# A change to a kernel

A Trainium2 kernel in Tile for eight cores. Each change is traced through the code before it is run; then its result is given, and at the end why.

## The inputs

From the reference program:

~~~python
D_MODEL = 1024
BATCH = 1
SEQ = 512
DEPTH = 2
GRID_W = 64
CTX_LEN = 256
ROPE_THETA = 10000.0
NORM_EPS = 1e-6
SUBLN_EPS = 1e-5
LN_EPS = 1e-5
Q_BLOCK = 128
A_GROUPS = 8
A_WIDTH = D_MODEL // 2
A_GROUP_DIM = A_WIDTH // A_GROUPS
A_CHUNK = 128
B_HEADS = 4
B_HEAD_DIM = 64
B_V_DIM = 2 * B_HEAD_DIM
B_WIDTH = B_HEADS * B_V_DIM
B_QK = B_HEADS * 2 * B_HEAD_DIM
EVEN_IN = 3 * A_WIDTH + 2 * B_QK + 2 * B_WIDTH
EVEN_MIX = A_WIDTH + B_WIDTH
EVEN_SPLITS = (A_WIDTH, 2 * A_WIDTH, 3 * A_WIDTH, 3 * A_WIDTH + B_QK,
               3 * A_WIDTH + 2 * B_QK, 3 * A_WIDTH + 2 * B_QK + B_WIDTH)
C_HEADS = 8
C_NOPE = 128
C_ROPE = 64
C_V = 128
C_Q_RANK = 256
C_KV_RANK = 128
C_WIDTH = C_HEADS * C_V
ODD_IN = C_Q_RANK + C_KV_RANK + C_ROPE + C_WIDTH
ODD_SPLITS = (C_Q_RANK, C_Q_RANK + C_KV_RANK, C_Q_RANK + C_KV_RANK + C_ROPE)
N_EVEN = (DEPTH + 1) // 2
N_ODD = DEPTH // 2
kernel_name = 'hybrid_gmlp_diffattn_mla_prefix_dit'
F32 = jnp.float32
~~~

The reference program's inputs, by name, type and shape, before any split over the cores:

~~~text
x: bfloat16 [1, 512, 1024]
c: bfloat16 [1, 1024]
ctx: bfloat16 [1, 256, 1024]
c_ctx: bfloat16 [1024]
norm_w: bfloat16 [2, 1024]
ada_w: bfloat16 [2, 1024, 3072]
ada_b: bfloat16 [2, 3072]
even_w_in: bfloat16 [1, 1024, 3584]
a_ws: bfloat16 [1, 8, 128, 128]
a_bs: bfloat16 [1, 8, 128]
a_ln_w: bfloat16 [1, 512]
a_ln_b: bfloat16 [1, 512]
b_lq1: bfloat16 [1, 64]
b_lk1: bfloat16 [1, 64]
b_lq2: bfloat16 [1, 64]
b_lk2: bfloat16 [1, 64]
b_subln_w: bfloat16 [1, 128]
even_w_out: bfloat16 [1, 1024, 1024]
odd_w_in: bfloat16 [1, 1024, 1472]
c_q_norm_w: bfloat16 [1, 256]
c_wq_b: bfloat16 [1, 256, 1536]
c_kv_norm_w: bfloat16 [1, 128]
c_wkv_b: bfloat16 [1, 128, 2048]
odd_w_out: bfloat16 [1, 1024, 1024]
final_w: bfloat16 [1024]
~~~

## The kernel

This version passes the check below. Parts that the changes do not touch are left out, as marked.

~~~python
import math
import numpy as np
import concourse.bass as bass
from concourse import mybir
from concourse.libnrt import PhysicalAddress, get_dma_mask_from_physical, logical_to_physical_core_id
BF = mybir.dt.bfloat16
FH = mybir.dt.float16
F32 = mybir.dt.float32
ACT = mybir.ActivationFunctionType
OP = mybir.AluOpType
AX = mybir.AxisListType
GROUPS = [list(range(8))]
CORES = ("core_a", "core_b", "hbm")
PAIRS = ("core_a", "core_b")
P = 128
LAM_INIT = 0.8 - 0.6 * math.exp(-0.3 * 0)
# ... lines 17 to 82 left out
def kernel(tc, ins, outs):
# ... lines 84 to 92 left out
    def after(dma, inst):
        tc.add_manual_dep(dma.ins, inst.ins.name,
                          mybir.DependencyInfo(mybir.DependencyClass.Sync, mybir.DependencyReason.DATA),
                          reason="paced load")
    from contextlib import ExitStack
    with ExitStack() as st:
        sb = st.enter_context(tc.sbuf_pool(name="sb", bufs=1))
        wk = st.enter_context(tc.sbuf_pool(name="wk", bufs=2))
        pbig = st.enter_context(tc.psum_pool(name="pbig", bufs=2))
        pacc = st.enter_context(tc.psum_pool(name="pacc", bufs=2))
        ptr = st.enter_context(tc.psum_pool(name="ptr", bufs=1))
        pts = st.enter_context(tc.psum_pool(name="pts", bufs=1))
        st.enter_context(tc.manual_schedule(engines={E.PE, E.Activation, E.DVE, E.Pool, E.SP}))
        def big(name, shape=(P, 2, 512), dt=F32):
            return pbig.tile(list(shape), dt, name=name, tag="big")
        def acc(name, shape=(P, 512), dt=F32):
            return pacc.tile(list(shape), dt, name=name, tag="acc")
        turn = [0]
        def trp(name, shape, dt=F32):
            n = int(np.prod(shape[1:])) * mybir.dt.size(dt)
            turn[0] ^= 1
            if turn[0] or n > 1536:
                turn[0] = 1
                return ptr.tile(list(shape), dt, name=name, tag="tr")
            return pts.tile(list(shape), dt, name=name, tag="ts")
        dz = sb.tile([P, P], BF, name="dz")
        def warm(n, out):
            for _ in range(n):
                nc.tensor.matmul(out, dz[:], dz[:], start=True, stop=True)
        def tile(name, shape, dt=F32, tag=None):
            return sb.tile(list(shape), dt, name=name, tag=tag or name)
        mm = nc.tensor.matmul
        V, A, G = nc.vector, nc.scalar, nc.gpsimd
# ... lines 126 to 131 left out
        cmat = tile("cmat", [P, 2 * P], FH)
        A.dma_start(out=cmat[:], in_=c_mat[:, 0:2 * P])
        rowsA = tile("rowsA", [22, P], BF)
        A.dma_start(out=rowsA[0:16, :], in_=ins["norm_w"].rearrange("l (b c) -> (l b) c", c=P))
        A.dma_start(out=rowsA[16:22, :], in_=ins["ada_b"].rearrange("l (b c) -> (l b) c", c=P))
        xt = tile("xt", [P, 3, 1024], BF, "xt")
        xl_v = ins["x"][0].rearrange("(f t p) d -> p f t d", f=2, p=P)
        xc_v = ins["ctx"][0].rearrange("(f p) d -> p f d", p=P)
# ... lines 140 to 148 stand in the diff
        W = {}
        def load_seg(nm):
            W[nm] = tile("W_" + nm, [P, 8, P], BF)
            return nc.sync.dma_start(out=W[nm][:], in_=wv[:, :, SRC[nm], bass.ds(hb, 1), :].rearrange("p k h c -> p k (h c)"))
        chalf = tile("chalf", [P, 224])
        cm2 = tile("cm2", [P, 3 * P], FH)
        rowsB = tile("rowsB", [13, P], BF)
        aws = tile("aws", [P, 2, P], BF)
        bs2 = tile("bs2", [2, P], BF)
        lnb = tile("lnb", [P, P], BF)
        lv = tile("lv", [1, 4, 64], BF)
        for i, nm in enumerate(["b_lq1", "b_lk1", "b_lq2", "b_lk2"]):
            G.dma_start(out=lv[:, i, :], in_=ins[nm][:, :])
        mhalf = tile("mhalf", [P, 4])
        G.memset(mhalf[:], -0.5)
        ones = tile("ones", [P, P], BF)
        G.memset(ones[:], 1.0)
        hones = tile("hones", [P, P], BF)
        G.memset(hones[:], 0.5)
        eps6 = tile("eps6", [P, 1])
        G.memset(eps6[:], 1e-6)
        one1 = tile("one1", [1, P])
        G.memset(one1[:], 1.0)
        idh = cmat[:, 0:P]
        roth = cmat[:, P:2 * P]
        sel2 = cm2[0:2, 0:P]
        idb = tile("idb", [P, P], BF)
        G.tensor_copy(idb[:], idh)
        idf = tile("idf", [P, P])
        G.tensor_copy(idf[:], idh)
        def rsqrt_ms(out, ss, n, eps):
            w = ss.shape[-1]
            G.tensor_scalar(out=out, in0=ss, scalar1=1.0 / n, scalar2=eps, op0=OP.mult, op1=OP.add)
            G.tensor_tensor(out=out, in0=out, in1=mhalf[0:ss.shape[0], 0:w], op=OP.pow)
        lp = tile("lp", [1, 2, 64])
        G.dma_start(out=rowsB[0:1, :], in_=ins["b_subln_w"][:, :])
        G.dma_start(out=rowsB[1:2, :], in_=ins["a_ln_w"][:, :])
        G.dma_start(out=rowsB[2:4, :], in_=ins["c_q_norm_w"][0].rearrange("(b c) -> b c", c=P))
        G.dma_start(out=rowsB[4:5, :], in_=ins["c_kv_norm_w"][:, :])
        G.dma_start(out=rowsB[5:13, :], in_=ins["final_w"].rearrange("(b c) -> b c", c=P))
        G.dma_start(out=bs2[:], in_=ins["a_bs"][0])
        condf = tile("condf", [P, 2, 8])
        V.tensor_copy(condf[:], cond[:])
        cth = tile("cth", [P, 2, 8])
        A.activation(out=cth[:], in_=condf[:], func=ACT.Tanh, scale=0.5)
        V.scalar_tensor_tensor(out=condf[:], in0=cth[:], scalar=1.0, in1=condf[:], op0=OP.add, op1=OP.mult)
        sc = tile("sc", [P, 8, 2], FH)
        V.tensor_scalar(out=sc[:], in0=condf[:].rearrange("p c k -> p k c"), scalar1=0.5, scalar2=None, op0=OP.mult)
# ... lines 197 to 202 stand in the diff
        nlam1 = tile("nlam1", [1, 1])
        V.tensor_tensor(out=nlam1[:], in0=le[:, 1:2], in1=le[:, 0:1], op=OP.subtract)
        V.tensor_scalar(out=nlam1[:], in0=nlam1[:], scalar1=-LAM_INIT, scalar2=None, op0=OP.add)
        def ada_mm(w, layer, n=0):
            pmt = trp("pm%d" % layer, (P, 136)) if layer == 0 else acc("pm1", (P, 136))
            pm = pmt[:, 0:6].rearrange("p (a b) -> p a b", a=3)
            warm(n, pmt[:, 8:136])
            for j in range(3):
                for k in range(8):
                    mm(pm[:, j, :], w[:, k, j * P:(j + 1) * P], sc[:, k, :], start=(k == 0), stop=(k == 7))
            return pm
        nlam = tile("nlam", [P, 1])
        def ada_mine(pm, layer):
            mine = tile("mine%d" % layer, [P, 3, 2])
# ... lines 217 to 222 stand in the diff
        V.tensor_copy(vcA[:], vr[:])
        lps = acc("lps", (P, 1))
# ... lines 225 to 255 stand in the diff
        nc.sync.dma_start(out=chalf[:], in_=c_half[bass.ds(half, 1), :, :].rearrange("a p c -> p (a c)"))
        load_seg("q")
        load_seg("av")
        load_seg("au")
# ... lines 260 to 272 stand in the diff
        for i, tb in enumerate([cosT, sinT]):
            G.tensor_tensor(out=tb[:], in0=chalf[:, 72 * i:72 * i + 4].unsqueeze(2).to_broadcast([P, 4, 64]),
                            in1=chalf[:, 72 * i + 8:72 * i + 72].unsqueeze(1).to_broadcast([P, 4, 64]), op=OP.mult)
# ... lines 276 to 284 stand in the diff
        xm = tile("xm", [P, 8, 384], FH)
# ... lines 286 to 291 stand in the diff
        for k in range(8):
            if k < 6:
                A.activation(out=xm[:, k, 256:384], in_=xB[:, k, :], func=ACT.Identity, scale=s0[:, k, 1:2], bias=m0[:, k, 1:2])
# ... lines 295 to 301 stand in the diff
                mm(ps, W[seg][:, k, :], xm[:, k, :], start=(k == 0), stop=(k == 7))
        def rope_rest(seg, ps, dst):
            pre = wk.tile([P, 256], FH, name="pre", tag="pre")
            A.copy(pre[:], ps[:, 0:256])
            A.copy(dst[:, 256:384], ps[:, 256:384])
            t1 = wk.tile([P, 256], F32, name="t1", tag="t1")
            V.tensor_tensor(out=t1[:], in0=ps[:, 0:256], in1=cosF, op=OP.mult)
            pr = acc("pr_" + seg, (P, 256))
            mm(pr[:], roth, pre[:], start=True, stop=True)
            t2 = wk.tile([P, 256], F32, name="t2", tag="t2")
            V.tensor_tensor(out=t2[:], in0=pr[:], in1=sinF, op=OP.mult)
            return V.tensor_tensor(out=dst[:, 0:256], in0=t1[:], in1=t2[:], op=OP.add)
# ... lines 314 to 327 stand in the diff
        for t in range(3):
            for k in range(8):
                mm(ps[:, t, :], xm[:, k, t * P:(t + 1) * P], W["av"][:, k, :], start=(k == 0), stop=(k == 7))
        for t in range(3):
            A.activation(out=gv[:, t, :], in_=ps[:, t, :], func=ACT.Gelu, accum_out=st_[:, 0, t:t + 1])
        for t in range(3):
            j2 = wk.tile([P, P], F32, name="j2", tag="j2")
            V.scalar_tensor_tensor(out=j2[:], in0=gv[:, t, :], scalar=1.0, in1=gv[:, t, :], op0=OP.mult, op1=OP.mult,
                                   accum_out=st_[:, 1, t:t + 1])
# ... lines 337 to 339 left out
        xo_c = ins["ctx"][0].rearrange("(f s j) d -> s f j d", f=2, s=8)
        for f in range(2):
            nc.sync.dma_start(out=xown[48 * f:48 * f + 32, :], in_=xo_l[bass.ds(pid, 1), f, :, :].rearrange("s j d -> (s j) d"))
            nc.sync.dma_start(out=xown[48 * f + 32:48 * f + 48, :], in_=xo_c[bass.ds(pid, 1), f, :, :].rearrange("s j d -> (s j) d"))
        ckr = tile("ckr", [P, 2, 96])
# ... lines 345 to 351 stand in the diff
        sendA = tile("sendA", [P, 8, 48], BF)
        recA = tile("recA", [P, 8, 48], BF)
        recB = tile("recB", [P, 8, 48], BF)
        ev1 = tile("ev1", [P, 8, 3, 2])
# ... lines 356 to 360 left out
        def at_s(t, hfs=(0, 1), ms_=(0, 1)):
            if t not in S0:
                S0[t] = [big("S"), big("S")]
            for m in ms_:
                for hf in hfs:
                    ql = qT[64 * m:64 * m + 64, t * P:(t + 1) * P]
                    lo, hi = (0, 384) if t < 2 else (256, 384)
                    mm(S0[t][m][:, hf, 0:hi - lo], ql, kT[hf][64 * m:64 * m + 64, lo:hi], start=True, stop=True)
        nm8s = {}
        def at_max(t, m):
            n = 384 if t < 2 else 128
            nm = wk.tile([P, 1], F32, name="nm", tag="nm", bufs=4)
            V.reduce_max(out=nm[:], in_=S0[t][m][:, :, 0:n], axis=AX.XY, negate=True)
            nm8 = wk.tile([P, 1], F32, name="nm8", tag="nm8", bufs=4)
            V.tensor_scalar(out=nm8[:], in0=nm[:], scalar1=0.125, scalar2=None, op0=OP.mult)
            nm8s[t, m] = nm8
        def at_exp(t, m):
            n = 384 if t < 2 else 128
            if m == 0:
                sm[t] = wk.tile([P, 2], F32, name="sm", tag="sm")
            e = wk.tile([P, 2, 384], BF, name="e%d" % m, tag="e%d" % m)
            A.activation(out=e[:, :, 0:n], in_=S0[t][m][:, :, 0:n], func=ACT.Exp, scale=0.125, bias=nm8s[t, m][:],
                         accum_out=sm[t][:, m:m + 1])
            es[t, m] = e
        D0 = {}
        def at_diag(t):
            rc = wk.tile([P, 2], F32, name="rc", tag="rc")
            V.reciprocal(rc[:], sm[t][:])
            D = wk.tile([P, 2, P], BF, name="D", tag="D")
            V.tensor_scalar(out=D[:, 0, :], in0=idb[:], scalar1=rc[:, 0:1], scalar2=None, op0=OP.mult)
            V.tensor_scalar(out=D[:, 1, :], in0=idb[:], scalar1=rc[:, 1:2], scalar2=nlam[:], op0=OP.mult, op1=OP.mult)
            D0[t] = D
        pTs = {}
        def at_tr(t):
            pTs[t] = wk.tile([P, 2, 3, P], BF, name="pT", tag="pT")
            hn = 3 if t < 2 else 1
            for hf in range(2):
                tp = acc("pTp", (P, 3, P))
                for i in range(hn):
                    for m in range(2):
                        mm(tp[:, i, :], es[t, m][:, hf, i * P:(i + 1) * P], D0[t][:, m, :], start=(m == 0), stop=(m == 1))
                A.copy(pTs[t][:, hf, 0:hn, :], tp[:, 0:hn, :])
        def at_o(t):
            O = trp("O", (P, P))
            n = 3 if t < 2 else 1
            for hf in range(2):
                for i in range(n):
                    mm(O[:], pTs[t][:, hf, i, :], Vt[hf][:, i if t < 2 else 2, :], start=(hf == 0 and i == 0), stop=(hf == 1 and i == n - 1))
            Ot[t] = O
        post = {}
        def at_post(t, hold=None):
            if hold is not False:
                O = Ot[t]
                so = wk.tile([P, 1], F32, name="so", tag="so")
                j2 = wk.tile([P, P], F32, name="j2", tag="j2")
                A.activation(out=j2[:], in_=O[:], func=ACT.Square, accum_out=so[:])
                ro = wk.tile([P, 1], F32, name="ro", tag="ro")
                rsqrt_ms(ro[:], so[:], 128.0, 1e-5)
                post[t] = (O, ro)
                if hold:
                    return None
            O, ro = post[t]
            on = wk.tile([P, P], FH, name="on", tag="on")
            V.tensor_scalar(out=on[:], in0=O[:], scalar1=ro[:], scalar2=None, op0=OP.mult)
            op_ = acc("onT", (P, P), FH)
            nc.tensor.transpose(op_[:], on[:], idh)
            return V.scalar_tensor_tensor(out=send_cols(sendB, t), in0=tok_cols(op_[:], t), scalar=wsub[:],
                                          in1=tok_cols(zg[:, t * P:(t + 1) * P], t), op0=OP.mult, op1=OP.mult)
        def pair_send(cc, sem, dst, src):
            for arm in tc.SwitchCoreId([E.Pool], n=256):
                rank = arm.logical % 8
                pa = PhysicalAddress.from_phys(logical_to_physical_core_id(arm.logical - rank + (rank ^ 1), arm.node_id_4), node_id=arm.node_id_4)
                cc.remote_dma(dst, src, remote_sem=sem, pid=pa.pnc, routing_id=pa.rid,
                              dma_engine_mask=get_dma_mask_from_physical(arm.pa.phys, pa.phys))
        with tc.collective(replica_groups=GROUPS, shared_outs=[kT[1][:], Vt[1][:], stall[:]], sems=3) as cc:
            rk, rv, r = cc.sems
            pair_send(cc, rk, kT[1][:], kT[0][:])
            at_s(0, hfs=(0,))
            ps_au = trp("ps_au", (P, 384))
            proj(ps_au[:], "au")
            gu = tile("gu", [P, 384])
            A.activation(out=gu[:], in_=ps_au[:], func=ACT.Gelu)
            A.preload_act_table_set("exp_and_others")
            inc = cc.remote_dma_broadcast_einops(stall[:], st_[:].rearrange("p a b -> p (a b)"), remote_sem=r, repeat="R p f -> S p R f")
            cc.wait_inc(rk, 16, acquire=[kT[1][:]])
# ... lines 446 to 548 stand in the diff
            xoT = tile("xoT", [P, 8, 96], BF)
            A.copy(xoT[:], xop[:])
            A.preload_act_table_set("natural_log_exp_and_others")
            def expand(name, src, dt=F32, eng=G):
                t = tile(name, [P, 8, 2, 48], dt)
                for f in range(2):
# ... lines 555 to 569 stand in the diff
        nc.sync.dma_start(out=wq[:], in_=ins["c_wq_b"][0].rearrange("(k p) c -> p k c", p=P))
        W1z = tile("W1z", [P, 8, 1024], BF)
# ... lines 572 to 591 stand in the diff
        ms = pts.tile([P, 96], F32, name="ms", tag="ts")
# ... lines 593 to 599 stand in the diff
        for k in range(8):
            down(k, t1h[:, k, :], k == 0, False)
        for q in range(4):
            sl = slice(2 * q, 2 * q + 2)
            V.tensor_tensor(out=h1[:, sl, :], in0=Hq[q][:], in1=g0e[:, sl, :], op=OP.mult)
            (G if q < 2 else V).tensor_tensor(out=h1[:, sl, :], in0=h1[:, sl, :], in1=xoT[:, sl, :], op=OP.add)
            A.activation(out=hsq[:, sl, :], in_=h1[:, sl, :], func=ACT.Square)
            for bb in (2 * q, 2 * q + 1):
                mm(ms[:], ones[:], hsq[:, bb, :], start=(bb == 0), stop=(bb == 7))
        tab = tile("tab", [P, 4, 2, 2, 32])
        for f in range(2):
            for u in range(2):
                G.tensor_tensor(out=tab[:, :, u, f, :], in0=chalf[:, 144 + 4 * f:148 + 4 * f].unsqueeze(2).to_broadcast([P, 4, 32]),
                                in1=chalf[:, 152 + 32 * u:184 + 32 * u].unsqueeze(1).to_broadcast([P, 4, 32]), op=OP.mult)
        wqr = tile("wqr", [P, 2, P], BF)
        G.tensor_copy(wqr[:, :, 0:64], wq[:, :, 128:192])
        wsrc = wq[:, :, 128:192].rearrange("p k (s a b) -> p k s a b", s=2, a=2)
        wdst = wqr[:, :, 64:128].rearrange("p k (s a b) -> p k s a b", s=2, a=2)
        for a in range(2):
            G.tensor_copy(wdst[:, :, :, a, :], wsrc[:, :, :, 1 - a, :])
        for q in range(2):
            V.tensor_tensor(out=h1s[:, 4 * q:4 * q + 4, :], in0=h1[:, 4 * q:4 * q + 4, :], in1=s1e[:, 4 * q:4 * q + 4, :], op=OP.mult)
        lnv = tile("lnv", [P, 96])
        A.activation(out=lnv[:], in_=ms[:], func=ACT.Ln, scale=1.0 / 1024, bias=eps6[:])
        rs = tile("rs", [P, 96])
        A.activation(out=rs[:], in_=lnv[:], func=ACT.Exp, scale=-0.5)
# ... lines 626 to 632 left out
        A.activation(out=dsq[:], in_=dn[:, 0:3, :], func=ACT.Square)
# ... lines 634 to 643 left out
        A.activation(out=lnd[:], in_=msd[:], func=ACT.Ln, scale=1.0 / 128, bias=eps6[:])
        rd = tile("rd", [P, 2, 96])
        A.activation(out=rd[:], in_=lnd[:], func=ACT.Exp, scale=-0.5)
# ... lines 647 to 649 left out
        V.tensor_tensor(out=k1t[:], in0=krp[:], in1=ckr[:], op=OP.mult)
        V.tensor_tensor(out=skv[:, 1, :], in0=k1t[:, 0, :], in1=k1t[:, 1, :], op=OP.add)
        V.scalar_tensor_tensor(out=skv[:, 0, :], in0=dn[:, 0, :], scalar=vcB[:, 4:5], in1=rd[:, 0, :], op0=OP.mult, op1=OP.mult)
        for k in range(2):
            gate_q = V.scalar_tensor_tensor(out=sq[:, k, :, :], in0=dn[:, 1 + k, :].rearrange("p (f j) -> p f j", f=2)[:, :, 0:32],
                                            scalar=vcB[:, 2 + k:3 + k], in1=rd[:, 1, :].rearrange("p (f j) -> p f j", f=2)[:, :, 0:32],
                                            op0=OP.mult, op1=OP.mult)
        A.preload_act_table_set("exp_and_others")
        Wo1 = tile("Wo1", [P, 8, 1024], BF, "xt")
        wo1v = ins["odd_w_out"][0].rearrange("(k p) c -> p k c", p=P)
        for i in range(4):
            d = nc.sync.dma_start(out=Wo1[:, 2 * i:2 * i + 2, :], in_=wo1v[:, 2 * i:2 * i + 2, :])
            if i == 0:
                after(d, gate_q)
        KV = tile("KV", [P, 2, 8, 96], FH)
        CQ = tile("CQ", [P, 2, 8, 64], FH)
        with tc.collective(replica_groups=GROUPS, shared_outs=[KV[:], CQ[:]], sems=2) as cc:
            ra, rb = cc.sems
            inc = cc.remote_dma_broadcast_einops(KV[:], skv[:], remote_sem=ra, repeat="R p a c -> S p a R c")
            inc2 = cc.remote_dma_broadcast_einops(CQ[:], sq[:].rearrange("p a f j -> p a (f j)"), remote_sem=rb, repeat="R p a c -> S p a R c")
            cc.wait_inc(ra, inc, acquire=[KV[:]])
            cc.wait_inc(rb, inc2, acquire=[CQ[:]])
# ... lines 672 to 688 stand in the diff
        kn = tile("kn", [P, 2, 384], FH)
        kp = big("kp")
        for j in range(2):
            mm(kp[:, j, 0:384], wkv[:, 0:P], ckvT[:, 384 * j:384 * j + 384], start=True, stop=True)
        A.copy(kn[:, 0, :], kp[:, 0, 0:384])
# ... lines 694 to 707 stand in the diff
        rO = tile("rO", [P, 8, 64], BF)
        S1, e1, sm1 = {}, {}, {}
        def l1_s(t):
            S1[t] = big("S1")
            for j in range(2):
                mm(S1[t][:, j, 0:384], qn[:, t * P:(t + 1) * P], kn[:, j, :], start=True, stop=False)
                mm(S1[t][:, j, 0:384], qr[:, t * P:(t + 1) * P], krT[:, 384 * j:384 * j + 384], start=False, stop=True)
        nm1 = {}
        def l1_max(t):
            nm = wk.tile([P, 1], F32, name="nm", tag="nm", bufs=4)
            V.reduce_max(out=nm[:], in_=S1[t][:, :, 0:384], axis=AX.XY, negate=True)
            nm8 = wk.tile([P, 1], F32, name="nm8", tag="nm8", bufs=4)
            V.tensor_scalar(out=nm8[:], in0=nm[:], scalar1=isq, scalar2=None, op0=OP.mult)
            nm1[t] = nm8
        def l1_exp(t):
            e = wk.tile([P, 2, 384], BF, name="e0", tag="e0")
            sm1[t] = wk.tile([P, 1], F32, name="sm1", tag="sm1")
            A.activation(out=e[:], in_=S1[t][:, :, 0:384], func=ACT.Exp, scale=isq, bias=nm1[t][:], accum_out=sm1[t][:])
            e1[t] = e
        D1, p1 = {}, {}
        def l1_diag(t):
            rc = wk.tile([P, 1], F32, name="rc1", tag="rc1")
            V.reciprocal(rc[:], sm1[t][:])
            D1[t] = wk.tile([P, P], FH, name="D1", tag="D1")
            V.tensor_scalar(out=D1[t][:], in0=idh, scalar1=rc[:], scalar2=None, op0=OP.mult)
        tps = {}
        def l1_tr(t):
            for hf in range(2):
                tps[hf] = acc("pTp", (P, 3, P))
                for i in range(3):
                    mm(tps[hf][:, i, :], e1[t][:, hf, i * P:(i + 1) * P], D1[t][:], start=True, stop=True)
        def l1_ev(t):
            p1[t] = wk.tile([P, 2, 3, P], BF, name="pT", tag="pT")
# ... lines 741 to 755 stand in the diff
            for j in range(3):
# ... lines 757 to 764 stand in the diff
        l1_max(2)
        l1_s(3)
        l1_ev(0)
        l1_exp(2)
        l1_o(0)
# ... lines 770 to 786 stand in the diff
            (r,) = cc.sems
            inc = cc.remote_dma_broadcast_einops(rO[:], sO[:], remote_sem=r, rearrange="R p S f -> S p R f")
            H2 = [acc("H2a", (P, 4, 64)), acc("H2b", (P, 4, 64))]
            warm(24, H2[0][:].rearrange("p a b -> p (a b)")[:, 0:P])
            cc.wait_inc(r, inc, acquire=[rO[:]])
        og = tile("og", [P, 8, 64], BF)
        for q in range(2):
            V.scalar_tensor_tensor(out=og[:, 4 * q:4 * q + 4, :], in0=rO[:, 4 * q:4 * q + 4, :], scalar=0.5,
                                   in1=zs[:, 4 * q:4 * q + 4, :], op0=OP.mult, op1=OP.mult)
# ... lines 796 to 799 left out
        ss2p = pts.tile([64, 1], F32, name="ss2p", tag="ts")
        fT = [big("fT0", (P, 4, P)), big("fT1", (P, 4, P))]
        for b in range(8):
            for i in range(8):
                mm(H2[b // 4][:, b % 4, :], Wo1[:, i, b * P:(b + 1) * P], og[:, i, :], start=(i == 0), stop=(i == 7))
        for q in range(2):
            sl = slice(4 * q, 4 * q + 4)
            V.tensor_tensor(out=h2[:, sl, :], in0=H2[q][:], in1=m1[:, 16 + 4 * q:20 + 4 * q, 0:1].to_broadcast([P, 4, 64]), op=OP.mult)
# ... lines 808 to 816 left out
        A.activation(out=ln2[:], in_=ss2p[:], func=ACT.Ln, scale=1.0 / 1024, bias=eps6[0:64, :])
        r2 = tile("r2", [64, 1])
        A.activation(out=r2[:], in_=ln2[:], func=ACT.Exp, scale=-0.5)
        A.activation(out=fo[:, 0:512], in_=fT[0][0:64, :, :].rearrange("p a b -> p (a b)"), func=ACT.Copy, scale=r2[:])
        V.tensor_scalar(out=fo[:, 512:1024], in0=fT[1][0:64, :, :].rearrange("p a b -> p (a b)"), scalar1=r2[:], scalar2=None, op0=OP.mult)
        ov = outs[0][0].rearrange("(f s j) d -> f j s d", f=2, s=8)
        with tc.collective(replica_groups=GROUPS, shared_outs=[fall[:]], sems=1) as cc:
            (r,) = cc.sems
# ... lines 825 to 827 left out
            for arm in tc.SwitchCoreId([E.Pool], n=256):
                rank = arm.logical % 8
                pa = PhysicalAddress.from_phys(logical_to_physical_core_id(arm.logical - rank, arm.node_id_4), node_id=arm.node_id_4)
                if rank:
                    cc.remote_dma(fall[:, rank, :], fo[:], remote_sem=r, pid=pa.pnc, routing_id=pa.rid,
                                  dma_engine_mask=get_dma_mask_from_physical(arm.pa.phys, pa.phys))
                else:
                    cc.wait_entry_barrier(synchronizes=[fall[:]])
                    cc.wait_inc(r, total, acquire=[fall[:]])
# ... lines 837 to 840 left out
~~~

## The check

Each version is built for the chip and then run in the instruction-level simulator with its race detector on. The run must end, and the outputs must be finite and agree with the reference within bounds. A version can fail by a data race, a semaphore race, a deadlock, NaN or inf, wrong values, a read of memory that it has not written, or a refusal by the build. The simulator fills memory that was never written with NaN and refuses most reads of bytes that still belong to an earlier tile. Tile gives a tile its slot at its first write; tiles of one tag take their slots in the order in which the code first writes them, while other ready work may be reordered; a deadlock over slots is found when the kernel is built. The race detector takes semaphore waits and drains, with what follows from them, as order. Queue order serves between TensorE's matmuls and transposes, except in the row-tile case below; on another engine it does not order a compute instruction's write after an earlier compute instruction's read, whatever the distance. It also counts as data races, when nothing orders them, two engines on one PSUM bank and 32-partition quadrant, reads included; two matmuls from different row tiles of one tiling mode into one bank and quadrant; and two Pool instructions in which different Q7 cores both read or both write the same 16 partitions, the cores being counted from each operand's start partition. A wait on an engine's compute instruction covers its earlier compute instructions. Most reads of SBUF or PSUM bytes last written under another tensor's name are refused, padding included.

## Change 1, to the kernel above

~~~diff
--- before.py
+++ after.py
@@ -140,9 +140,9 @@
         def load_x(t):
             nc.sync.dma_start(out=xt[:, t:t + 1, :], in_=xl_v[:, bass.ds(half, 1), t:t + 1, :].rearrange("p f t d -> p (f t) d"))
         load_x(0)
+        load_x(1)
         ada0 = tile("ada0", [P, 8, 384], BF)
         nc.sync.dma_start(out=ada0[:], in_=aw[0].rearrange("(p k) c -> p k c", k=8))
-        load_x(1)
         nc.sync.dma_start(out=xt[:, 2:3, :], in_=xc_v[:, bass.ds(half, 1), :])
         wv = ins["even_w_in"][0].rearrange("(k p) (s h c) -> p k s h c", p=P, s=7, h=4)
         SRC = {"au": 0, "av": 1, "az": 2, "q": 3, "k": 4, "bv": 5, "bz": 6}
@@ -197,6 +197,25 @@
         V.tensor_tensor(out=lp[:], in0=lv[:, 0:4:2, :], in1=lv[:, 1:4:2, :], op=OP.mult)
         ls = tile("ls", [1, 2])
         V.reduce_sum(out=ls[:], in_=lp[:], axis=AX.X)
+        ss0 = tile("ss0", [P, 3])
+        r0 = tile("r0", [P, 3])
+        xh = {}
+        xA = big("xA", (P, 2, 8, P), FH)
+        xB = acc("xB", (P, 8, P), FH)
+        xp = {0: xA[:, 0], 1: xA[:, 1], 2: xB[:]}
+        def x_sq(t):
+            junk = wk.tile([P, 1024], BF, name="junk", tag="junk")
+            A.activation(out=junk[:], in_=xt[:, t, :], func=ACT.Square, accum_out=ss0[:, t:t + 1])
+        def x_h(t):
+            xh[t] = wk.tile([P, 1024], FH, name="xh", tag="xh", bufs=3)
+            V.tensor_scalar(out=xh[t][:], in0=xt[:, t, :], scalar1=r0[:, t:t + 1], scalar2=None, op0=OP.mult)
+        def x_tr(t):
+            for k in range(8):
+                nc.tensor.transpose(xp[t][:, k, :], xh[t][:, k * P:(k + 1) * P], idh)
+        x_sq(0)
+        rsqrt_ms(r0[:, 0:1], ss0[:, 0:1], 1024.0, 1e-6)
+        x_sq(1)
+        rsqrt_ms(r0[:, 1:2], ss0[:, 1:2], 1024.0, 1e-6)
         le = tile("le", [1, 2])
         A.activation(out=le[:], in_=ls[:], func=ACT.Exp)
         A.preload_act_table_set("gelu_and_others")
@@ -217,6 +236,8 @@
             i = V.tensor_tensor(out=mine[:], in0=pm,
                                 in1=vcA[:, 16 + 3 * layer:19 + 3 * layer].unsqueeze(2).to_broadcast([P, 3, 2]), op=OP.add)
             return mine, i
+        wt = trp("wt", (P, P))
+        warm(44, wt[:])
         vr = trp("vrA", (P, 22), BF)
         nc.tensor.transpose(vr[:], rowsA[:], idb[0:22, 0:22])
         vcA = tile("vcA", [P, 22])
@@ -225,31 +246,20 @@
         mm(lps[:], one1[:], nlam1[:], start=True, stop=True)
         V.tensor_copy(nlam[:], lps[:])
         ev0 = tile("ev0", [P, 8, 3, 2])
-        ss0 = tile("ss0", [P, 3])
-        r0 = tile("r0", [P, 3])
-        xh = {}
-        xA = big("xA", (P, 2, 8, P), FH)
-        xB = acc("xB", (P, 8, P), FH)
-        xp = {0: xA[:, 0], 1: xA[:, 1], 2: xB[:]}
-        def x_sq(t):
-            junk = wk.tile([P, 1024], BF, name="junk", tag="junk")
-            if t == 2:
-                V.scalar_tensor_tensor(out=junk[:], in0=xt[:, t, :], scalar=1.0, in1=xt[:, t, :], op0=OP.mult, op1=OP.mult,
-                                       accum_out=ss0[:, t:t + 1])
-            else:
-                A.activation(out=junk[:], in_=xt[:, t, :], func=ACT.Square, accum_out=ss0[:, t:t + 1])
-        def x_h(t):
-            xh[t] = wk.tile([P, 1024], FH, name="xh", tag="xh", bufs=3)
-            V.tensor_scalar(out=xh[t][:], in0=xt[:, t, :], scalar1=r0[:, t:t + 1], scalar2=None, op0=OP.mult)
-        def x_tr(t):
-            for k in range(8):
-                nc.tensor.transpose(xp[t][:, k, :], xh[t][:, k * P:(k + 1) * P], idh)
-        x_sq(0)
-        rsqrt_ms(r0[:, 0:1], ss0[:, 0:1], 1024.0, 1e-6)
+        kps = trp("ps_k", (P, 384))
         x_h(0)
+        x_h(1)
         x_tr(0)
-        kps = trp("ps_k", (P, 384))
+        x_tr(1)
         pm0 = ada_mm(ada0, 0)
+        vr = trp("vrB", (P, 13), BF)
+        nc.tensor.transpose(vr[:], rowsB[:], idb[0:13, 0:13])
+        vcB = tile("vcB", [P, 13])
+        V.tensor_copy(vcB[:], vr[:])
+        wsub = tile("wsub", [P, 1])
+        G.tensor_scalar(out=wsub[:], in0=vcB[:, 0:1], scalar1=0.5 * (1.0 - LAM_INIT), scalar2=None, op0=OP.mult)
+        wln = tile("wln", [P, 1])
+        G.tensor_scalar(out=wln[:], in0=vcB[:, 1:2], scalar1=0.5, scalar2=None, op0=OP.mult)
         mine0, gate0 = ada_mine(pm0, 0)
         d = load_seg("k")
         after(d, gate0)
@@ -260,13 +270,11 @@
         nc.sync.dma_start(out=cm2[:], in_=c_mat[:, 2 * P:5 * P])
         nc.sync.dma_start(out=aws[:], in_=ins["a_ws"][0].rearrange("g p q -> p g q"))
         nc.sync.dma_start(out=lnb[:], in_=ins["a_ln_b"][:, :].to_broadcast([P, P]))
-        x_sq(1)
         x_sq(2)
         with tc.collective(replica_groups=GROUPS, shared_outs=[ev0[:]], sems=1) as cc:
             (r,) = cc.sems
             inc = cc.remote_dma_broadcast_einops(ev0[:], mine0[:], remote_sem=r, repeat="R p j c -> S p R j c")
-            for t in (1, 2):
-                rsqrt_ms(r0[:, t:t + 1], ss0[:, t:t + 1], 1024.0, 1e-6)
+            rsqrt_ms(r0[:, 2:3], ss0[:, 2:3], 1024.0, 1e-6)
             cc.wait_inc(r, inc, acquire=[ev0[:]])
         cosT = tile("cosT", [P, 4, 64])
         sinT = tile("sinT", [P, 4, 64])
@@ -276,9 +284,8 @@
         m0 = ev0[:].rearrange("p r j c -> p (r j) c")
         cosF = cosT[:].rearrange("p a b -> p (a b)")
         sinF = sinT[:].rearrange("p a b -> p (a b)")
-        for t in (1, 2):
-            x_h(t)
-            x_tr(t)
+        x_h(2)
+        x_tr(2)
         s0 = tile("s0", [P, 8, 2])
         V.scalar_tensor_tensor(out=s0[:], in0=m0[:, 8:16, :], scalar=1.0,
                                in1=vcA[:, 0:8].unsqueeze(2).to_broadcast([P, 8, 2]), op0=OP.add, op1=OP.mult)
@@ -286,6 +293,7 @@
         kT = [tile("kT0", [P, 384], FH), tile("kT1", [P, 384], FH)]
         qT = tile("qT", [P, 384], FH)
         dk = acc("dk", (P, P))
+        warm(14, dk[:])
         for k in range(8):
             V.tensor_scalar(out=xm[:, k, 0:256].rearrange("p (a b) -> p a b", a=2), in0=xA[:, :, k, :],
                             scalar1=s0[:, k, 0:1], scalar2=m0[:, k, 0:1], op0=OP.mult, op1=OP.add)
@@ -295,7 +303,6 @@
             else:
                 V.tensor_scalar(out=xm[:, k, 256:384], in0=xB[:, k, :], scalar1=s0[:, k, 1:2], scalar2=m0[:, k, 1:2],
                                 op0=OP.mult, op1=OP.add)
-            warm(2, dk[:])
             mm(kps[:], W["k"][:, k, :], xm[:, k, :], start=(k == 0), stop=(k == 7))
         def proj(ps, seg):
             for k in range(8):
@@ -314,14 +321,19 @@
         gate_k = rope_rest("k", kps, kT[0][:])
         d = load_seg("bv")
         after(d, gate_k)
+        load_seg("az")
+        load_seg("bz")
         ada1 = tile("ada1", [P, 8, 384], BF)
         for i in range(2):
             nc.sync.dma_start(out=ada1[:, 4 * i:4 * i + 4, :], in_=aw[1].rearrange("(p k) c -> p k c", k=8)[:, 4 * i:4 * i + 4, :])
-        load_seg("az")
-        load_seg("bz")
         qps = trp("ps_q", (P, 384))
         proj(qps[:], "q")
         rope_rest("q", qps, qT[:])
+        wsT = tile("wsT", [P, 2, P], BF)
+        tp = acc("wstp", (P, 2, P), BF)
+        for g in range(2):
+            nc.tensor.transpose(tp[:, g, :], aws[:, g, :], idb[:])
+        V.tensor_copy(wsT[:], tp[:])
         gv = tile("gv", [P, 3, P])
         st_ = tile("st_", [P, 2, 3])
         ps = acc("ps_av", (P, 3, P))
@@ -345,7 +357,7 @@
         nc.sync.dma_start(out=ckr[:].rearrange("p a b -> p (a b)"), in_=c_kr[bass.ds(pid, 1), :, :].rearrange("s p c -> p (s c)"))
         Wo = tile("Wo", [P, 8, 1024], BF, "Wo")
         wov = ins["even_w_out"][0].rearrange("(k p) c -> p k c", p=P)
-        for i in range(3):
+        for i in range(4):
             nc.sync.dma_start(out=Wo[:, 2 * i:2 * i + 2, :], in_=wov[:, 2 * i:2 * i + 2, :])
         Vt = [tile("Vt0", [P, 3, P], FH), tile("Vt1", [P, 3, P], FH)]
         sendB = tile("sendB", [P, 8, 48], BF)
@@ -446,103 +458,94 @@
             at_s(0, hfs=(1,))
             at_max(0, 0)
             at_exp(0, 0)
-            at_max(0, 1)
-            at_exp(0, 1)
             ps_v = trp("ps_v", (P, 3, P))
             for t in range(3):
                 for k in range(8):
                     mm(ps_v[:, t, :], xm[:, k, t * P:(t + 1) * P], W["bv"][:, k, :], start=(k == 0), stop=(k == 7))
+            at_max(0, 1)
             V.tensor_copy(Vt[0][:], ps_v[:])
+            at_exp(0, 1)
             pair_send(cc, rv, Vt[1][:], Vt[0][:])
-            at_s(1)
-            vr = trp("vrB", (P, 13), BF)
-            nc.tensor.transpose(vr[:], rowsB[:], idb[0:13, 0:13])
-            wsT = tile("wsT", [P, 2, P], BF)
-            tp = acc("wstp", (P, 2, P), BF)
-            for g in range(2):
-                nc.tensor.transpose(tp[:, g, :], aws[:, g, :], idb[:])
-            vcB = tile("vcB", [P, 13])
-            V.tensor_copy(vcB[:], vr[:])
-            V.tensor_copy(wsT[:], tp[:])
+            at_s(1, ms_=(0,))
+            at_max(1, 0)
+            ps_az = trp("ps_az", (P, 384))
+            proj(ps_az[:], "az")
+            at_s(1, ms_=(1,))
             at_diag(0)
+            at_exp(1, 0)
+            at_tr(0)
+            at_max(1, 1)
+            tz = wk.tile([P, 384], F32, name="tz", tag="tz")
+            A.activation(out=tz[:], in_=ps_az[:], func=ACT.Tanh, scale=0.5)
+            at_exp(1, 1)
+            uz = tile("uz", [P, 384])
+            V.scalar_tensor_tensor(out=uz[:], in0=tz[:], scalar=1.0, in1=ps_az[:], op0=OP.add, op1=OP.mult)
+            G.tensor_tensor(out=uz[:], in0=uz[:], in1=gu[:], op=OP.mult)
+            ps_bz = trp("ps_bz", (P, 384))
+            proj(ps_bz[:], "bz")
             cc.wait_inc(r, inc, acquire=[stall[:]])
             cc.wait_inc(rv, 16, acquire=[Vt[1][:]])
-        at_tr(0)
-        at_max(1, 0)
-        at_exp(1, 0)
-        at_max(1, 1)
-        at_exp(1, 1)
-        ps = trp("ps_az", (P, 384))
-        proj(ps[:], "az")
+        at_s(2, ms_=(0,))
+        at_max(2, 0)
+        at_o(0)
+        at_s(2, ms_=(1,))
+        at_diag(1)
+        at_tr(1)
+        at_max(2, 1)
         tz = wk.tile([P, 384], F32, name="tz", tag="tz")
-        A.activation(out=tz[:], in_=ps[:], func=ACT.Tanh, scale=0.5)
-        uz = tile("uz", [P, 384])
-        V.scalar_tensor_tensor(out=uz[:], in0=tz[:], scalar=1.0, in1=ps[:], op0=OP.add, op1=OP.mult)
-        G.tensor_tensor(out=uz[:], in0=uz[:], in1=gu[:], op=OP.mult)
-        at_s(2)
-        at_o(0)
-        at_diag(1)
-        wsub = tile("wsub", [P, 1])
-        G.tensor_scalar(out=wsub[:], in0=vcB[:, 0:1], scalar1=0.5 * (1.0 - LAM_INIT), scalar2=None, op0=OP.mult)
-        wln = tile("wln", [P, 1])
-        G.tensor_scalar(out=wln[:], in0=vcB[:, 1:2], scalar1=0.5, scalar2=None, op0=OP.mult)
+        A.activation(out=tz[:], in_=ps_bz[:], func=ACT.Tanh, scale=0.5)
+        at_exp(2, 0)
+        at_exp(2, 1)
+        zg = tile("zg", [P, 384])
+        V.scalar_tensor_tensor(out=zg[:], in0=tz[:], scalar=1.0, in1=ps_bz[:], op0=OP.add, op1=OP.mult)
+        at_post(0, hold=True)
         smk = tile("smk", [P, 8, 6])
         G.tensor_tensor(out=smk[:], in0=stall[:], in1=chalf[:, 216:224].unsqueeze(2).to_broadcast([P, 8, 6]), op=OP.mult)
         ssum = tile("ssum", [P, 6])
         V.reduce_sum(out=ssum[:], in_=smk[:].rearrange("p r s -> p s r"), axis=AX.X)
         mom = tile("mom", [P, 2, 3])
         V.tensor_scalar(out=mom[:].rearrange("p a b -> p (a b)"), in0=ssum[:], scalar1=1.0 / 512, scalar2=None, op0=OP.mult)
+        at_diag(2)
         var = tile("var", [P, 3])
         V.tensor_tensor(out=var[:], in0=mom[:, 0, :], in1=mom[:, 0, :], op=OP.mult)
         V.tensor_tensor(out=var[:], in0=mom[:, 1, :], in1=var[:], op=OP.subtract)
         V.tensor_scalar(out=var[:], in0=var[:], scalar1=0.0, scalar2=None, op0=OP.max)
         rln = tile("rln", [P, 3])
         rsqrt_ms(rln[:], var[:], 1.0, 1e-5)
-        at_tr(1)
-        at_max(2, 0)
-        at_exp(2, 0)
-        at_max(2, 1)
-        at_exp(2, 1)
-        pm1 = ada_mm(ada1, 1)
-        mine1, _ = ada_mine(pm1, 1)
-        ps = trp("ps_bz", (P, 384))
-        proj(ps[:], "bz")
-        tz = wk.tile([P, 384], F32, name="tz", tag="tz")
-        A.activation(out=tz[:], in_=ps[:], func=ACT.Tanh, scale=0.5)
-        zg = tile("zg", [P, 384])
-        V.scalar_tensor_tensor(out=zg[:], in0=tz[:], scalar=1.0, in1=ps[:], op0=OP.add, op1=OP.mult)
+        at_post(0, hold=False)
+        at_o(1)
+        at_post(1, hold=True)
+        at_tr(2)
+        vn = tile("vn", [P, 3, P], FH)
+        for t in range(3):
+            V.tensor_scalar(out=vn[:, t, :], in0=gv[:, t, :], scalar1=mom[:, 0, t:t + 1], scalar2=rln[:, t:t + 1],
+                            op0=OP.subtract, op1=OP.mult)
+        cps = trp("cps", (P, P))
+        for g in range(2):
+            mm(cps[64 * g:64 * g + 64, :], lnb[:, 64 * g:64 * g + 64], wsT[:, g, :], start=True, stop=False)
+            mm(cps[64 * g:64 * g + 64, :], sel2[:, 64 * g:64 * g + 64], bs2[:], start=False, stop=True)
+        Cm = tile("Cm", [P, P])
+        A.activation(out=Cm[:], in_=cps[:], func=ACT.Copy, scale=0.5)
         with tc.collective(replica_groups=GROUPS, shared_outs=[recA[:], recB[:], ev1[:]], sems=3) as cc:
             ra, rb, rm = cc.sems
-            im = cc.remote_dma_broadcast_einops(ev1[:], mine1[:], remote_sem=rm, repeat="R p j c -> S p R j c")
-            at_diag(2)
-            at_post(0)
-            at_o(1)
-            vn = tile("vn", [P, 3, P], FH)
-            for t in range(3):
-                G.tensor_scalar(out=vn[:, t, :], in0=gv[:, t, :], scalar1=mom[:, 0, t:t + 1], scalar2=rln[:, t:t + 1],
-                                op0=OP.subtract, op1=OP.mult)
-            at_tr(2)
-            cps = acc("cps", (P, P))
-            for g in range(2):
-                mm(cps[64 * g:64 * g + 64, :], lnb[:, 64 * g:64 * g + 64], wsT[:, g, :], start=True, stop=False)
-                mm(cps[64 * g:64 * g + 64, :], sel2[:, 64 * g:64 * g + 64], bs2[:], start=False, stop=True)
-            Cm = tile("Cm", [P, P])
-            A.activation(out=Cm[:], in_=cps[:], func=ACT.Copy, scale=0.5)
-            at_post(1)
             at_o(2)
+            at_post(2, hold=True)
             mx = acc("mx", (P, 3, P))
             for g in range(2):
                 for t in range(3):
                     mm(mx[64 * g:64 * g + 64, t, :], vn[:, t, 64 * g:64 * g + 64], wsT[:, g, :], start=True, stop=True)
+            at_post(1, hold=False)
             ta = tile("ta", [P, 3, P])
             V.scalar_tensor_tensor(out=ta[:], in0=mx[:], scalar=wln[:], in1=Cm[:].unsqueeze(1).to_broadcast([P, 3, P]),
                                    op0=OP.mult, op1=OP.add)
-            at_post(2, hold=True)
+            gate_b = at_post(2, hold=False)
             for t in range(3):
                 gate_a = V.tensor_tensor(out=send_cols(sendA, t), in0=tok_cols(ta[:, t, :], t), in1=tok_cols(uz[:, t * P:(t + 1) * P], t), op=OP.mult)
+            ib = cc.remote_dma_broadcast_einops(recB[:], sendB[:], remote_sem=rb, rearrange="R p S f -> S p R f")
             ia = cc.remote_dma_broadcast_einops(recA[:], sendA[:], remote_sem=ra, rearrange="R p S f -> S p R f")
-            gate_b = at_post(2, hold=False)
-            ib = cc.remote_dma_broadcast_einops(recB[:], sendB[:], remote_sem=rb, rearrange="R p S f -> S p R f")
+            pm1 = ada_mm(ada1, 1)
+            mine1, _ = ada_mine(pm1, 1)
+            im = cc.remote_dma_broadcast_einops(ev1[:], mine1[:], remote_sem=rm, repeat="R p j c -> S p R j c")
             xop = trp("xop", (P, 8, 96), BF)
             for k in range(8):
                 nc.tensor.transpose(xop[:, k, :], xown[:, k * P:(k + 1) * P], idb[0:96, 0:96])
@@ -555,15 +558,14 @@
                     eng.tensor_copy(t[:, :, f, 0:32], src[:, :, 0:1].to_broadcast([P, 8, 32]))
                     eng.tensor_copy(t[:, :, f, 32:48], src[:, :, 1:2].to_broadcast([P, 8, 16]))
                 return t[:].rearrange("p k f j -> p k (f j)")
+            g0e = expand("g0e", m0[:, 16:24, :], eng=V)
+            cc.wait_inc(rb, ib, acquire=[recB[:]])
+            cc.wait_inc(ra, ia, acquire=[recA[:]])
             cc.wait_inc(rm, im, acquire=[ev1[:]])
-            g0e = expand("g0e", m0[:, 16:24, :], eng=V)
-            cc.wait_inc(ra, ia, acquire=[recA[:]])
-            cc.wait_inc(rb, ib, acquire=[recB[:]])
-        d = nc.sync.dma_start(out=Wo[:, 6:8, :], in_=wov[:, 6:8, :])
-        after(d, gate_b)
         W1 = tile("W1", [P, 8, 448], BF)
         w1v = ins["odd_w_in"][0].rearrange("(k p) c -> p k c", p=P)
-        nc.sync.dma_start(out=W1[:], in_=w1v[:, :, 0:448])
+        d = nc.sync.dma_start(out=W1[:], in_=w1v[:, :, 0:448])
+        after(d, gate_a)
         wkv = tile("wkv", [P, 256], BF)
         nc.sync.dma_start(out=wkv[:], in_=ins["c_wkv_b"][0])
         wq = tile("wq", [P, 2, 192], BF)
@@ -572,20 +574,15 @@
         for i in range(3):
             nc.sync.dma_start(out=W1z[:, 3 * i:min(8, 3 * i + 3), :], in_=w1v[:, 3 * i:min(8, 3 * i + 3), 448:1472])
         m1 = ev1[:].rearrange("p r j c -> p (r j) c")
-        s1 = tile("s1", [P, 8, 2])
-        V.scalar_tensor_tensor(out=s1[:], in0=m1[:, 8:16, :], scalar=1.0,
-                               in1=vcA[:, 8:16].unsqueeze(2).to_broadcast([P, 8, 2]), op0=OP.add, op1=OP.mult)
-        s1e = expand("s1e", s1[:], eng=V)
-        t1h = expand("t1h", m1[:, 0:8, :], FH, eng=V)
         Hq = [acc("H0", (P, 2, 96)), acc("H1", (P, 2, 96)), big("H2", (P, 2, 96)), big("H3", (P, 2, 96))]
         rA = recA[:].rearrange("p (h f) j -> p h (f j)", f=2)
         rB = recB[:].rearrange("p (h f) j -> p h (f j)", f=2)
+        warm(20, Hq[3][:].rearrange("p a b -> p (a b)")[:, 0:P])
         for b in range(8):
             for h in range(4):
-                mm(Hq[b // 2][:, b % 2, :], Wo[:, h, b * P:(b + 1) * P], rA[:, h, :], start=(b % 2 == 0 and h == 0), stop=False,
+                mm(Hq[b // 2][:, b % 2, :], Wo[:, 4 + h, b * P:(b + 1) * P], rB[:, h, :], start=(b % 2 == 0 and h == 0), stop=False,
                    skip_group_check=True)
         dn = ptr.tile([P, 4, 96], F32, name="dn", tag="tr")
-        warm(24, dn[:].rearrange("p a b -> p (a b)")[:, 0:P])
         h1 = tile("h1", [P, 8, 96])
         h1s = tile("h1s", [P, 8, 96])
         hsq = tile("hsq", [P, 8, 96], BF)
@@ -593,7 +590,12 @@
         for q in range(4):
             for b in (2 * q, 2 * q + 1):
                 for h in range(4):
-                    mm(Hq[q][:, b % 2, :], Wo[:, 4 + h, b * P:(b + 1) * P], rB[:, h, :], start=False, stop=(h == 3), skip_group_check=True)
+                    mm(Hq[q][:, b % 2, :], Wo[:, h, b * P:(b + 1) * P], rA[:, h, :], start=False, stop=(h == 3), skip_group_check=True)
+        s1 = tile("s1", [P, 8, 2])
+        V.scalar_tensor_tensor(out=s1[:], in0=m1[:, 8:16, :], scalar=1.0,
+                               in1=vcA[:, 8:16].unsqueeze(2).to_broadcast([P, 8, 2]), op0=OP.add, op1=OP.mult)
+        s1e = expand("s1e", s1[:], eng=V)
+        t1h = expand("t1h", m1[:, 0:8, :], FH, eng=V)
         def down(k, mv, first, last):
             for i, (w, n) in enumerate([(W1[:, k, 256:384], P), (W1[:, k, 0:128], P), (W1[:, k, 128:256], P), (W1[:, k, 320:448], P)]):
                 mm(dn[0:n, i, :], w, mv, start=(first and i == 0), stop=last, skip_group_check=True)
@@ -672,17 +674,19 @@
         x1z = tile("x1z", [P, 8, 2, 32], FH)
         V.tensor_tensor(out=x1z[:], in0=x1[:].rearrange("p k (f j) -> p k f j", f=2)[:, :, :, 0:32],
                         in1=t1h.rearrange("p k (f j) -> p k f j", f=2)[:, :, :, 0:32], op=OP.add)
-        Z = [big("Za", (P, 4, 64)), big("Zb", (P, 4, 64))]
-        for b in range(8):
-            for k in range(8):
-                mm(Z[b // 4][:, b % 4, :], W1z[:, k, b * P:(b + 1) * P], x1z[:, k].rearrange("p f j -> p (f j)"), start=(k == 0), stop=(k == 7))
         zs = tile("zs", [P, 8, 64], BF)
-        for q in range(2):
+        def z_part(q, pool_tile):
+            for b in range(4):
+                for k in range(8):
+                    mm(pool_tile[:, b, :], W1z[:, k, (4 * q + b) * P:(4 * q + b + 1) * P], x1z[:, k].rearrange("p f j -> p (f j)"),
+                       start=(k == 0), stop=(k == 7))
+            return pool_tile
+        def z_gate(q, z):
             tz1 = wk.tile([P, 4, 64], F32, name="tz1", tag="tz1")
-            A.activation(out=tz1[:], in_=Z[q][:], func=ACT.Tanh, scale=0.5)
-            V.scalar_tensor_tensor(out=zs[:, 4 * q:4 * q + 4, :], in0=tz1[:], scalar=1.0, in1=Z[q][:], op0=OP.add, op1=OP.mult)
-        fall = tile("fall", [64, 8, 1024], BF, "Wo")
-        G.memset(fall[:], 0.0)
+            A.activation(out=tz1[:], in_=z[:], func=ACT.Tanh, scale=0.5)
+            V.scalar_tensor_tensor(out=zs[:, 4 * q:4 * q + 4, :], in0=tz1[:], scalar=1.0, in1=z[:], op0=OP.add, op1=OP.mult)
+        z0 = z_part(0, ptr.tile([P, 4, 64], F32, name="Za", tag="tr"))
+        z_gate(0, z0)
         ckvT = KV[:, 0, :, :].rearrange("p r c -> p (r c)")
         krT = KV[:, 1, :, :].rearrange("p r c -> p (r c)")
         cqT = [CQ[:, k, :, :].rearrange("p r c -> p (r c)") for k in range(2)]
@@ -694,14 +698,16 @@
         V.tensor_copy(kn[:, 1, :], kp[:, 1, 0:384])
         qn = tile("qn", [P, 512], FH)
         qr = tile("qr", [P, 512], FH)
-        ps = acc("ps_qn")
+        tabf = tab[:].rearrange("p s u f j -> p (s u f j)")
+        pq = acc("ps_qn")
         for k in range(2):
-            mm(ps[:], wq[:, k, 0:P], cqT[k], start=(k == 0), stop=(k == 1))
-        A.copy(qn[:], ps[:])
-        ps = acc("ps_qr")
+            mm(pq[:], wq[:, k, 0:P], cqT[k], start=(k == 0), stop=(k == 1))
+        pr = acc("ps_qr")
         for k in range(2):
-            mm(ps[:], wqr[:, k, :], cqT[k], start=(k == 0), stop=(k == 1))
-        V.tensor_tensor(out=qr[:], in0=ps[:], in1=tab[:].rearrange("p s u f j -> p (s u f j)"), op=OP.mult)
+            mm(pr[:], wqr[:, k, :], cqT[k], start=(k == 0), stop=(k == 1))
+        for lo, hi in [(0, P), (P, 512)]:
+            A.copy(qn[:, lo:hi], pq[:, lo:hi])
+            V.tensor_tensor(out=qr[:, lo:hi], in0=pr[:, lo:hi], in1=tabf[:, lo:hi], op=OP.mult)
         isq = (128 + 64) ** -0.5
         V1 = tile("V1", [P, 6, P], BF)
         sO = tile("sO", [P, 8, 64], BF)
@@ -741,15 +747,15 @@
             A.copy(p1[t][:, 0], tps[0][:])
             V.tensor_copy(p1[t][:, 1], tps[1][:])
         def l1_o(t):
-            O = trp("O1", (P, P))
+            O = ptr.tile([P, P], F32, name="O1", tag="tr")
             for j in range(6):
                 mm(O[:], V1[:, j, :], p1[t][:, j // 3, j % 3, :], start=(j == 0), stop=(j == 5))
             A.copy(sO[:, 2 * t:2 * t + 2, :].rearrange("p s j -> p (s j)"), O[:])
         fall = tile("fall", [64, 8, 1024], BF, "Wo")
         G.memset(fall[:], 0.0)
         l1_s(0)
+        l1_max(0)
         l1_s(1)
-        l1_max(0)
         l1_exp(0)
         vp = [acc("vp", (P, 3, P)), acc("vp", (P, 3, P))]
         for q in range(2):
@@ -757,8 +763,8 @@
                 mm(vp[q][:, j, :], ckvT[:, (3 * q + j) * P:(3 * q + j + 1) * P], wkv[:, P:2 * P], start=True, stop=True)
         l1_max(1)
         A.copy(V1[:, 0:3, :], vp[0][:])
+        A.copy(V1[:, 3:6, :], vp[1][:])
         l1_exp(1)
-        V.tensor_copy(V1[:, 3:6, :], vp[1][:])
         l1_s(2)
         l1_diag(0)
         l1_tr(0)
@@ -770,17 +776,19 @@
         l1_diag(1)
         l1_tr(1)
         l1_max(3)
+        z1 = z_part(1, pts.tile([P, 4, 64], F32, name="Zb", tag="ts"))
         l1_ev(1)
         l1_exp(3)
+        l1_diag(2)
         l1_o(1)
-        l1_diag(2)
         l1_tr(2)
+        l1_diag(3)
         l1_ev(2)
+        l1_tr(3)
         l1_o(2)
-        l1_diag(3)
-        l1_tr(3)
         l1_ev(3)
         l1_o(3)
+        z_gate(1, z1)
         A.preload_act_table_set("natural_log_exp_and_others")
         fo = tile("fo", [64, 1024], BF)
         with tc.collective(replica_groups=GROUPS, shared_outs=[rO[:]], sems=1) as cc:
~~~

### Trace

1. Hunks in order.
 - Loads: `load_x(1)` goes ahead of `ada0`.
 - The `x_*` helpers, `xA` (big) and `xB` (acc) move up; `x_sq` is always on ScalarE; statistics for t=0,1 run before `le`.
 - New tile `wt` (trp) with 44 warm matmuls.
 - `kps` is named before `x_h`; t=0,1 transposes precede `ada_mm`; `vrB`/`vcB`/`wsub`/`wln` move up behind `pm0`.
 - The first collective keeps only the t=2 rsqrt; 14 warm matmuls into `dk` replace two per k.
 - `az`/`bz` loads precede `ada1`; `wsT` moves before `ps_av`; `Wo` loads in four pieces.
 - Attention is reordered; `cps` goes from acc to trp; `vn` from Pool to VectorE; sends are ordered B, A, ev1.
 - The output projection takes B before A; warm goes into `Hq[3]` instead of `dn`.
 - Z is split into `Za` (tr) and `Zb` (ts), one of two `fall` tiles is dropped, `qn`/`qr` run in column parts, `O1` is always in tr, and the tail is reordered.

2. PSUM space: big is 2 slots of 4096 B (4 banks), acc 2 banks, tr 1, ts 1, so 8 banks. No pool changes size. `xA` is 2·8·128·2 = 4096 B and `xB` 2048 B; both fit.

3. Early statistics. `x_sq(0)` writes `ss0[:, 0:1]`, Pool makes `r0[:, 0:1]`, and `x_h(0)` reads it; likewise t=1, while t=2 comes after `x_sq(2)`. Each `r0` column has its writer before its reader. `junk` has 2 buffers and three users; the third waits for a ScalarE write that depends on nothing later. Does Square need another table after the gelu preload? The old `x_sq(1)` stood behind the same preload, and the build inserts any load needed, so the cost is at most time.

4. The `trp` turns, run by hand on printed calls: `wt` 1→tr, `vrA` 0→ts, `ps_k` 1→tr, `pm0` 0→ts, `vrB` 1→tr, `ps_q` 0→ts, `ps_au` tr, `ps_v` ts, `ps_az` tr, `ps_bz` ts, O(0) tr, O(1) ts, `cps` tr, O(2) ts, `xop` tr (8·96·2 = 1536 B, not above 1536). `ps_k`, `ps_q` and `ps_v` are also exactly 1536 B, so the override never fires.

5. `ps_k` and `vrB` share the single tr slot, and `ps_k` is named first. Is that a cycle? `kps` is first written by `mm(kps[:], W["k"]...)`, well after `V.tensor_copy(vcB[:], vr[:])`. Slots go at the first write, so the order is `wt`, `vrB`, `kps`, each released before the next. `vrB` reads `rowsB` (Pool DMAs issued earlier) and `idb`.

6. ts and tr from there: `vrA` ends at the `vcA` copy before `pm0`; `pm0` ends in `ada_mine` before `ps_q`. `ps_au` waits for `kps`, read out by `rope_rest`; `ps_v` for `qps`, likewise. `ps_az` waits for the Gelu; `ps_bz` for the `Vt[0]` copy; O(0) for `uz`; O(1) for `zg`. `cps` waits for O(0), last read by `on` in `at_post(0, hold=False)`, issued earlier.

7. O(2) needs the ts slot of O(1), whose last reader is `on` in `at_post(1, hold=False)`, written after `at_o(2)`. A deadlock over slots? TensorE stops at `at_o(2)`. VectorE then has the three `vn` instructions, which need `gv`, `mom` and `rln`, and next `on`(1), which needs O(1) and `ro`(1). `ro`(1) comes from ScalarE's Square of O(1) and Pool's rsqrt, both ahead of the t=2 ones on their queues. None of these waits for TensorE beyond `at_o(1)`. `on`(1) therefore runs, O(1) is released, and `at_o(2)` starts. The transpose of `on`(1) stands behind `mx`, but the release does not need it. This is a stall, not a cycle.

8. big slots: `at_s(1, ms_=(0,))` takes the bank pair of S(0,0), freed by `at_exp(0, 0)`; m=1 follows `at_exp(0, 1)`. For t=2 both t=1 exps are already issued. The list makes two tile objects at once, but each gets its slot at its own first write.

9. wk rotations: `nm`/`nm8` have 4 buffers; the fifth use, `at_max(2, 0)`, follows `at_exp(0, 0)`. `sm`(2) follows `at_diag(0)`; `e`(2) follows `at_tr(0)`; `D`(2) likewise; `pT`(2) follows `at_o(0)`; `ro`(2) follows `at_post(0, hold=False)`. `tz` has two users.

10. acc: `lps`, `xB`, `dk`, `pr_k`, `pr_q`, `wstp`, `ps_av`, then pairs of `pTp`, with `onT`(0) before the last pair. `dk` is never read, so it ends with the warm matmuls; `xB` ends in the k loop. Later, `mx` and `onT`(1) hold both slots; `onT`(1) is emptied by its `scalar_tensor_tensor` and `mx` by `ta`, both before `onT`(2). `pm1` then `H0`/`H1` follow.

11. Queue waits in the second collective: Pool runs `uz` between the pair send and its waits. It needs ScalarE's `tz` and TensorE's `az` projection, which need only a load on SP. The sends `rk`, `r` and `rv` precede their waits, so no core waits on a peer that has not sent. Every read of `Vt[1]` (`at_o`) follows `acquire=[Vt[1][:]]`.

12. `vn` on VectorE: fp32 input and two [P,1] fp32 scalars of the same dtype, FH output; legal. `cps` in trp: both column halves end before `Cm`; its two-row matmul with `sel2` is as before.

13. Third collective: `ib`, `ia` and `im` use `rb`, `ra` and `rm` separately, each waited with its own count. `s1` and `t1h` read `ev1` after the `rm` wait. `gate_a` exists when `after(d, gate_a)` uses it.

14. Output projection: B pairs with `Wo[:, 4 + h]`, A with `Wo[:, h]`; the start is on the B half, the stop on the A half. Does the warm in `Hq[3]` leave bits set? It covers columns 0–127. At b=6, h=0 `start` clears the bits of the whole bank in all four quadrants, as the Trainium skill states under PSUM; b=7 then overwrites columns 96–191 and the rest accumulate. `dn` without warm: `down(0, ...)`, i=0, starts with n=P and clears its bank; i=1..3 overwrite.

15. Removed `Wo` piece: the fourth is now loaded with the others, into a tag with no earlier tile. Its old wait only paced it. The remaining `fall` takes tag "Wo" after the projection, with its own memset.

16. Layer 1: `Za` follows `dn`, whose last printed read is `gate_q`. `O1(0)` follows `z_gate(0)`. `Zb` in ts follows `ms`, read by the Ln; the allocation of `msd` is on lines left out. `ss2p` follows `z_gate(1)`. `z_part(1)` indexes blocks 4..7; correct. Each `b` group ends before the next start in that bank.

17. `pq` and `pr` are in two acc banks, so the `qn` copies and `qr` multiplies collide with nothing. The column parts 0–127 and 128–511 cover 512.

18. Tail: `l1_ev(2)` precedes `l1_tr(3)`, so `tps` is not overwritten early; `D1`(3) follows `l1_tr(1)`; `e`(3) also; `pT`(3) follows `l1_o(1)`; `sm1`(3) follows `l1_diag(1)`. No missing release.

19. No fault is found. The riskiest access is the first write of O(2) while O(1) is still unread by `on`; `V.tensor_scalar(out=on[:], in0=O[:], scalar1=ro[:], ...)` for t=1 closes it, since it depends on no later TensorE work. The forecast is a pass, with some doubt left by hidden lines.

Verdict before the run: it passes the check (chance of passing: 80 in 100).

### Result

The version passed the check.

## Why change 1 passed

A near version deadlocked:

~~~text
concourse.bass_interp.DeadlockException: Deadlock detected!
Tile O1_1802 (needed by I-1803, InstMatmult from kernel.py::752) is waiting for a slot of tag 'ts' of pool 'pts' (bufs=1); all of that tag's slots are held by Zb_1728.
If the tiles on a line above must be live at the same time, raise bufs= for their tag or give some of them another tag.
Core 0, ins I-1804, InstMatmult from kernel.py::752 deadlocked waiting for instruction I-1803, InstMatmult from kernel.py::752 to start in instruction I-1804
Core 0, ins I-1805, InstMatmult from kernel.py::752 deadlocked waiting for instruction I-1804, InstMatmult from kernel.py::752 to start in instruction I-1805
[cut]
~~~

From that version to this one:

~~~diff
--- before.py
+++ after.py
@@ -686,5 +686,5 @@
             A.activation(out=tz1[:], in_=z[:], func=ACT.Tanh, scale=0.5)
             V.scalar_tensor_tensor(out=zs[:, 4 * q:4 * q + 4, :], in0=tz1[:], scalar=1.0, in1=z[:], op0=OP.add, op1=OP.mult)
-        z0 = z_part(0, trp("Za", (P, 4, 64)))
+        z0 = z_part(0, ptr.tile([P, 4, 64], F32, name="Za", tag="tr"))
         z_gate(0, z0)
         ckvT = KV[:, 0, :, :].rearrange("p r c -> p (r c)")
@@ -748,5 +748,5 @@
             V.tensor_copy(p1[t][:, 1], tps[1][:])
         def l1_o(t):
-            O = trp("O1", (P, P))
+            O = ptr.tile([P, P], F32, name="O1", tag="tr")
             for j in range(6):
                 mm(O[:], V1[:, j, :], p1[t][:, j // 3, j % 3, :], start=(j == 0), stop=(j == 5))
@@ -777,5 +777,5 @@
         l1_tr(1)
         l1_max(3)
-        z1 = z_part(1, trp("Zb", (P, 4, 64)))
+        z1 = z_part(1, pts.tile([P, 4, 64], F32, name="Zb", tag="ts"))
         l1_ev(1)
         l1_exp(3)
~~~

The tightest place is the layer 1 tail. `z1 = z_part(1, pts.tile(...))` puts `Zb` in the single ts slot, and its last reader, `z_gate(1, z1)`, stands after `l1_o(3)`. Nothing in between may need ts.

`O = ptr.tile([P, P], F32, name="O1", tag="tr")` ensures that. All four `O1` tiles use tr, each emptied by its own `A.copy(sO...)`. `Za` is read by `z_gate(0, z0)` before the first `O1`, and the next printed ts tile, `ss2p`, comes after `z_gate(1, z1)`.

The near version took all three names from `trp`, which alternates. The printed calls leave the turn at tr with `xop`, so `Za` would be ts, O1(0) tr, `Zb` ts, O1(1) tr, O1(2) ts. The message agrees: an `O1` tile waits for 'ts', held by `Zb_1728`. The message prints no t, but it is t=2: after `Zb` in ts the only `trp` calls before `z_gate(1, z1)` are O1(1) in tr, O1(2) in ts and O1(3) in tr.

The Tanh that must read `Zb` stands on ScalarE behind the copy of that same `O1`, so neither moves. The rule, from the check's text and the message: a slot passes on only after its holder's last access, here with bufs=1 and a fixed queue order. That deadlock is found at build, so nothing reaches a chip.

The trace in hindsight. The forecast was right. One step rests on false premises, though its conclusion stands. Step 11 treats `cc.wait_inc` as a wait in Pool's queue; by default it holds no engine, and this core's later accesses of the buffers in `acquire=` wait for the count. Nor do `tz` and the az projection need only a load on SP: TensorE and ScalarE reach them behind `at_s(0, hfs=(1,))` and `at_exp(0, 0)`, which need the peer's `kT[1]`. No cycle follows, since the `rk` send stands before both and Pool issues the `rv` send before `uz`. Step 16 came nearest: "`ss2p` follows `z_gate(1)`" and "`O1(0)` follows `z_gate(0)`" cover both ends, and step 1 notes that `O1` is always in tr. But no step asked what would need ts between `z_part(1` and `z_gate(1, z1)`, the point the near run shows to be decisive.

Step 19 named another place, O(2) against O(1). Its reasoning holds, because `on` for t=1 needs no TensorE work beyond `at_o(1)`.

Step 4 counted printed calls only, and step 16 left `msd` open. The pass settles that no slot cycle arises there; it does not show which tag `msd` has.

To carry over. When the last read of a PSUM tile whose tag has bufs=1 is moved far behind its write, list every tile of that tag first written in between, counting an alternating helper's turns, and check that nothing that waits for them stands ahead of that last read, or of an instruction it needs, on the same queue.
